# A change to a kernel

A Trainium2 kernel in raw Bass. Each change is traced through the code before it is run; then its result is given, and at the end why.

## The inputs

From the reference program:

~~~python
D_MODEL = 1024
BATCH = 1
SEQ = 128
DEPTH = 1
DEC_BATCH = 1
DEC_SEQ = 512
PAST_LEN = 256
GRID_W = 64
RET_HEADS = 4
RET_KD = D_MODEL // 8
RET_VD = D_MODEL // 4
RET_CHUNK = 128
DIFF_HEADS = 8
DIFF_HD = D_MODEL // 16
Q_BLOCK = 128
ROPE_BASE = 10000.0
N_GROUPS = 4
EXPERTS_PER_GROUP = 8
N_EXPERTS = N_GROUPS * EXPERTS_PER_GROUP
EXPERT_TOP_K = 2
EXPERT_FF = D_MODEL // 4
NORM_EPS = 1e-6
RET_QK_W = RET_HEADS * RET_KD
RET_V_W = RET_HEADS * RET_VD
DIFF_QK_W = DIFF_HEADS * 2 * DIFF_HD
DIFF_V_W = DIFF_HEADS * 2 * DIFF_HD
IN_WIDTHS = (RET_QK_W, RET_QK_W, RET_V_W, RET_V_W, DIFF_QK_W, DIFF_QK_W, DIFF_V_W, D_MODEL, D_MODEL)
IN_SPLITS = tuple(sum(IN_WIDTHS[:i + 1]) for i in range(len(IN_WIDTHS) - 1))
IN_W = sum(IN_WIDTHS)
kernel_name = 'hybrid_retention_diffattn_hmoe_diffusion_step'
F32 = jnp.float32
~~~

The reference program's inputs, by name, type and shape:

~~~text
x_prompt: float32 [1, 128, 1024]
x_sample: float32 [1, 512, 1024]
cache_diff_k: float32 [1, 1, 256, 8, 2, 64]
cache_diff_v: float32 [1, 1, 256, 8, 128]
state_ret_fwd: float32 [1, 1, 4, 128, 256]
state_ret_bwd: float32 [1, 1, 4, 128, 256]
c: float32 [1, 1024]
c_ctx: float32 [1024]
w_ada: float32 [1, 1024, 6144]
b_ada: float32 [1, 6144]
norm1_g: float32 [1, 1024]
norm2_g: float32 [1, 1024]
w_in: float32 [1, 1024, 8192]
ret_decay_fwd: float32 [1, 4]
ret_decay_bwd: float32 [1, 4]
ret_norm_g: float32 [1, 1024]
diff_lambda_q1: float32 [1, 64]
diff_lambda_k1: float32 [1, 64]
diff_lambda_q2: float32 [1, 64]
diff_lambda_k2: float32 [1, 64]
diff_subln_g: float32 [1, 128]
w_ret_o: float32 [1, 1024, 1024]
w_diff_o: float32 [1, 1024, 1024]
w_o: float32 [1, 1024, 1024]
router_group_w: float32 [1, 1024, 4]
router_group_b: float32 [1, 4]
router_expert_w: float32 [1, 1024, 32]
router_expert_b: float32 [1, 32]
moe_w_gate: float32 [1, 32, 1024, 256]
moe_w_up: float32 [1, 32, 1024, 256]
moe_w_down: float32 [1, 32, 256, 1024]
final_norm_g: float32 [1024]
~~~

## The kernel

This version passes the check below. Parts that the changes do not touch are left out, as marked.

~~~python
from contextlib import ExitStack
import numpy as np
import concourse.bass as bass
from concourse import mybir
F32 = mybir.dt.float32
F32R = mybir.dt.float32r
BF16 = mybir.dt.bfloat16
I32 = mybir.dt.int32
U32 = mybir.dt.uint32
ALU = mybir.AluOpType
ACT = mybir.ActivationFunctionType
AXX = mybir.AxisListType.X
P = 128
D = 1024
KC = D // P
HK = KC // 2
NT = 5
PT = NT - 1
N512 = 512
N256 = 256
RH, RK, RV = 4, 128, 256
AH, DH = 8, 64
CTX = 256
KEYS = 512 + CTX
GRP, EPG, NE, FF = 4, 8, 32, 256
BLK = 64
PAIRS = NE // 2
OVER = 20
SLOTS = (NE + OVER) * BLK
NPAIR = (NE + OVER) // 2
NOWHERE = 4096
EPS = 1e-6
BIG = 1e30
def host_constants():
# ... lines 35 to 55 left out
    at, off = 0, {}
# ... lines 57 to 74 left out
    at, roff = 0, {}
# ... lines 76 to 79 left out
def build(nc, a, o, coff, roff, nconst, nroute):
    ctx = ExitStack()
    with ctx:
        sem_names = {}
        def sem(name):
            s = ctx.enter_context(nc.semaphore(name))
            sem_names[name] = s
            return s
# ... lines 88 to 92 left out
        def at(kb, n, kb_end=None):
            v = arena[:, int(kb * KB):int(kb * KB) + n]
            return v
        def split_at(name, kb, k, n, dt=F32R):
            return nc.alloc_sbuf_tensor_at(name, [P, k, n], dt, offset=arena_base + int(kb * 1024))
        def tiles(kb, t, n):
            return at(kb, t * n).rearrange("p (t n) -> p t n", t=t)
# ... lines 100 to 128 left out
        sm, ks = at(70, N512), tiles(72, 2, N512)
# ... lines 130 to 144 left out
        x1 = tiles(0, NT, D)
# ... lines 146 to 152 left out
        h2 = [at(206, D), at(80, D)]
# ... lines 154 to 156 left out
        R = lambda k: route[:, roff[k][0]:roff[k][1]]
        rw = at(84, KC * 36).rearrange("p (k n) -> p k n", k=KC)
        rb = at(85.25, 36)
        w_gu = [at(k, KC * 2 * FF).rearrange("p (g k f) -> p g k f", k=KC, g=2) for k in (28, 52, 86, 138, 162, 118)]
        w_dn = [at(k, 2 * D).rearrange("p (k n) -> p k n", k=2) for k in (44, 68, 102, 110, 20)]
        w_dn.append(arena[:, 134 * KB:(134 + 48) * KB].rearrange("p (k n) -> p k n", k=2)[:, :, 0:D])
        xg, xgT = tiles(178, 2, D), [at(186 + 4 * i, D).rearrange("p (k n) -> p k n", k=KC) for i in range(2)]
# ... lines 164 to 171 stand in the diff
            def __call__(self, n, dt=F32):
                words = n if dt == F32 else n // 2
                v = at(self.kb, words)
# ... lines 175 to 179 left out
        early = Scratch(178, 186)
        g_max, g_top = early(NT), early(NT)
        g_eq, g_hot = by_tile(early(NT * GRP)), by_tile(early(NT * GRP))
        e_m, e_eq = by_tile(early(NT * NE)), by_tile(early(NT * NE))
# ... lines 184 to 190 stand in the diff
        late = Scratch(190, 198)
# ... lines 192 to 206 left out
        ov_cmp = over_tmp[:, 0:OVER // 2 * NE].rearrange("p (j e) -> p j e", j=OVER // 2)
# ... lines 208 to 214 stand in the diff
        neg_half = sb("neg_half", [P, 48])
# ... lines 216 to 222 left out
        masks = sb("masks", [P, 12 * P])
        ret_mask = masks[:, 0:RH * P].rearrange("p (h n) -> p h n", h=RH)
        q_dec = masks[:, RH * P:].rearrange("p (h n) -> p h n", h=8)
        rw_scaled = masks[:, 0:2 * KC * 36].rearrange("p (s k n) -> p s k n", s=2, k=KC)
        rw_shift = masks[:, 600:600 + KC * 36].rearrange("p (k n) -> p k n", k=KC)
        shift_sum = masks[:, 900:900 + 72].rearrange("p (s n) -> p s n", s=2)
# ... lines 229 to 234 stand in the diff
        var_e, ret_rstd = sb("var_e", [P, RH]), sb("ret_rstd", [P, RH])
# ... lines 236 to 238 left out
        ps = ctx.enter_context(nc.psum_tensor("ps", [P, 8, N512], F32))
        B = lambda i: ps[:, i, :]
        psf = ps[:].rearrange("p b n -> p (b n)")
# ... lines 242 to 246 left out
        y_dram = nc.dram_tensor("y_rows", [2 * NT * P, D], F32).ap()
        mod_dram = nc.dram_tensor("mod_rows_dram", [2, 6 * D], F32).ap()
# ... lines 249 to 253 left out
        UNITS = [(s, kh) for s in SECTIONS for kh in range(2)]
# ... lines 255 to 277 left out
        def unit(s, kh, after=()):
# ... lines 279 to 287 left out
        def section(s, after=()):
# ... lines 289 to 345 left out
        for s, hh, half in (("rg0", 0, None), ("rg0", 1, None), ("rg1", 0, 0), ("rg1", 1, 1)):
# ... lines 347 to 387 left out
        first = []
# ... lines 389 to 411 left out
        last = [("mm", "wo1", 0, 0), ("cv", len(UNITS) - 1), ("mm", "wo1", 1, 0), ("R", 0, 0), ("mm", "wo1", 2, 0), ("L", 0, 0),
# ... lines 413 to 496 left out
        act_set, dve_set, pool_set, pe_set = sem("act_set"), sem("dve_set"), sem("pool_set"), sem("pe_set")
        dve_chain, act_chain, pool_chain = sem("dve_chain"), sem("act_chain"), sem("pool_chain")
        ssq_ready, rstd_ready, xn_ready = sem("ssq_ready"), sem("rstd_ready"), sem("xn_ready")
# ... lines 500 to 513 left out
        st_h2 = [sem("st_h2_0"), sem("st_h2_1")]
        ld_x1, ld_route, ld_row2 = sem("ld_x1"), sem("ld_route"), sem("ld_row2")
        squares, roots, h2_ready, pe_x1t, x1t_read, pe_logits, pe_lb = (sem(x) for x in
            ("squares", "roots", "h2_ready", "pe_x1t", "x1t_read", "pe_logits", "pe_lb"))
        route_d, route_a, pe_rank, pe_table, idx_ready = (sem(x) for x in
# ... lines 519 to 526 stand in the diff
        (ov_free, ov_idx, ov_x, ov_w, ov_xt, ov_xr, ov_gu, ov_tanh, ov_half, ov_act, ov_aT, ov_ar, ov_dn, ov_y,
         ov_st) = (sem("ov_" + x) for x in ("free", "idx", "x", "w", "xt", "xr", "gu", "tanh", "half",
                                   "act", "aT", "ar", "dn", "y", "st"))
        ld_y = ld_x
        ov_take = sem("ov_take")
        x2_ready, fin_ready, ld_fin = (sem(x) for x in ("x2_ready", "fin_ready", "ld_fin"))
        fin_scaled, pe_sum = sem("fin_scaled"), sem("pe_sum")
        st_fin = sem("st_fin")
        n_freed = {"A": count["A"], "D": count["D"]}
# ... lines 536 to 542 left out
        def _(sp):
# ... lines 544 to 652 left out
            def load_gate_up(e, slot):
                for g, w in enumerate((a["moe_w_gate"], a["moe_w_up"])):
                    sp.dma_start(w_gu[slot][:, g, :, :], w[0, e].rearrange("(p k) f -> p k f", p=P)).then_inc(ld_gu[slot], 16)
            def load_down(e, slot):
                sp.dma_start(w_dn[slot], a["moe_w_down"][0, e].rearrange("(p k) n -> p k n", p=P)).then_inc(ld_dn[slot], 16)
            def load_expert(e, slot):
                load_gate_up(e, slot)
                load_down(e, slot)
            for e in plan:
# ... lines 662 to 676 left out
                elif e[0] == "N" and e[1] < NT - 2:
                    t = e[1]
                    sp.wait_ge(h2_ready, t + 1)
                    sp.dma_start(h2_dram[t * P:(t + 1) * P, :], h2[t % 2]).then_inc(st_h2[t % 2], 16)
# ... lines 681 to 685 left out
                elif e[0] == "att_end":
                    residual()
                    sp.dma_start(route, a["route"]).then_inc(ld_route, 16)
                    sp.dma_start(n2_row, a["norm2_g"][0].partition_broadcast(P)).then_inc(ld_route, 16)
                elif e[0] == "dense":
                    n = e[1]
                    item = dense[n]
                    if n in unit_end:
# ... lines 694 to 699 stand in the diff
                            load_expert(0, 0)
                        elif UNITS[i] == ("wd0", 1):
                            load_expert(1, 1)
# ... lines 703 to 726 left out
                    elif item == ("T4", "m", PT, 1):
                        sp.wait_ge(pe_dense, n + 1)
                        for i in range(2):
                            sp.dma_start(scale2[:, i, :], mod_dram[i, 4 * D:5 * D].partition_broadcast(P)).then_inc(ld_row2, 16)
                            sp.dma_start(shift2[:, i, :], mod_dram[i, 3 * D:4 * D].partition_broadcast(P)).then_inc(ld_row2, 16)
            sp.wait_ge(pe_logits, NT)
# ... lines 733 to 738 stand in the diff
                    load_gate_up(e + i, slot + i)
                sp.wait_ge(pe_dn, p + 1)
                for i in range(2):
                    load_down(e + i, slot + i)
            next_weights(0, 6, 0)
            next_weights(1, 8, 2)
# ... lines 745 to 764 stand in the diff
                        sp.wait_ge(ov_free, j + 1)
                        for i in range(2):
                            e = sp.value_load(ov_exp[0:1, bass.ds(2 * j + i, 1)], min_val=0, max_val=NE - 1)
                            for g, w in enumerate((a["moe_w_gate"], a["moe_w_up"])):
                                sp.dma_start(w_gu[i][:, g, :, :], w[0, bass.ds(e, 1)].rearrange("o (p k) f -> p (o k) f", p=P)).then_inc(ov_w, 16)
                            sp.dma_start(w_dn[i], a["moe_w_down"][0, bass.ds(e, 1)].rearrange("o (p k) n -> p (o k) n", p=P)).then_inc(ov_w, 16)
                        sp.wait_ge(ov_st, 16 * j + 16)
                        sp.sem_inc(ov_free, 1)
# ... lines 773 to 776 left out
            for t in range(NT):
                sp.dma_start(y1[:, t, :], y_dram[t * P:(t + 1) * P, :]).then_inc(ld_y[t], 16)
                sp.dma_start(y2[:, t, :], y_dram[(NT + t) * P:(NT + t + 1) * P, :]).then_inc(ld_y[t], 16)
# ... lines 780 to 787 stand in the diff
        @block.tensor
        def _(pe):
            ident = C("ident")
            pe.wait_ge(ld_const, 16)
            pe.wait_ge(dve_set, 1)
            pe.transpose(B(7)[:, 0:57], rows[0:57, :], ident[0:57, 0:57]).then_inc(pe_set, 1)
# ... lines 794 to 1103 left out
            def gathered(slot):
                for k in range(KC):
# ... lines 1106 to 1113 stand in the diff
                return mm
            def hidden(slot):
# ... lines 1116 to 1118 left out
            def down(slot, e0):
                for n in range(2):
                    for k in range(2):
                        for i in range(2):
                            mm = pe.matmul(B(5 + n)[BLK * i:BLK * (i + 1), :], act_aT[slot][:, k, BLK * i:BLK * (i + 1)],
                                           w_dn[e0 + i][:, k, n * N512:(n + 1) * N512], start=(k == 0), stop=(k == 1))
                return mm
            def pair_gathered(p, par, turn):
                pe.wait_ge(ld_xg[par], 16 * turn + 16)
                pe.wait_ge(xt_read, p)
                gathered(par).then_inc(pe_xt, 1)
            def pair(p, par, slot, turn, wturn, first=False, last=False):
                for i in range(2):
                    pe.wait_ge(ld_gu[slot + i], 32 * wturn + 32)
                pe.wait_ge(xt_read, p + 1)
                gate_up(par, slot, 2 + par).then_inc(pe_gu, 1)
                if first:
                    pe.wait_ge(route_d, 7)
                    places(B(7)[:, 64:], hot_rank_o, lambda x, i: by_block[:, x, :, :].rearrange("p v (n i) -> p i v n", i=2)[:, i, :, :],
                           3 * OVER // 2)
                if not last:
                    pair_gathered(p + 1, 1 - par, turn + par)
                pe.wait_ge(gu_act, p + 1)
                hidden(par).then_inc(pe_aT, 1)
                pe.wait_ge(aT_read, p + 1)
# ... lines 1144 to 1150 stand in the diff
            pe.wait_ge(ld_xg[0], 16)
            gathered(0).then_inc(pe_xt, 1)
            pair(0, 0, 0, 0, 0, first=True)
            pair(1, 1, 2, 0, 0)
            pair(2, 0, 4, 1, 0)
            with pe.Fori(0, (PAIRS - 6) // 2) as i:
# ... lines 1157 to 1191 stand in the diff
                    with pe.If(n_over > 2 * j):
# ... lines 1193 to 1196 left out
                        gate_up(0, 0, 2).then_inc(ov_gu, 1)
                        pe.wait_ge(ov_act, j + 1)
# ... lines 1199 to 1215 stand in the diff
            def link(ins):
                chain[0] += 1
                ins.then_inc(act_chain, 1)
                act.wait_ge(act_chain, chain[0])
            act.wait_ge(ld_rows, 16 * 7)
            act.activation(rows_t[0:16, :], rows[0:16, :], ACT.Tanh, scale=0.5).then_inc(act_set, 1)
            for t in range(NT):
                act.wait_ge(ld_x[t], 16)
                if t:
                    act.wait_ge(ssq_ready, t)
                act.activation(square_t, xn[:, t, :], ACT.Square, accum_out=ssq[:, t:t + 1]).then_inc(ssq_ready, 1)
            def decay_logs():
                act.wait_ge(dve_set, 3)
                act.activation(dec_e[:], dec_n[:], ACT.Exp, scale=-1.0).then_inc(act_set, 1)
                act.wait_ge(dve_set, 4)
                act.activation(dec_e[:], dec_n[:], ACT.Ln).then_inc(act_set, 1)
            def decay_tables():
                act.wait_ge(dve_set, 5)
# ... lines 1234 to 1240 left out
            def high_weights(i):
                act.wait_ge(ld_w[w_buf(i)], 16 * w_turn(i))
                act.copy(w_hi[w_buf(i)][:], w_raw[w_buf(i)]).then_inc(w_rounded, 1)
            def rows_of_chunk(c):
                act.wait_ge(pe_chunk, c + 1)
                if c >= 2:
                    act.wait_ge(pe_select, c - 1)
                act.copy(mod_rows[:, c % 2, :], B(6 + c % 2)).then_inc(chunk_rows, 1)
            def high_chunk(c):
                whole, high, _ = left["h"]
# ... lines 1251 to 1254 left out
                for k in (2 * c, 2 * c + 1):
                    cc = slice(k * P, (k + 1) * P)
                    for ts, i in ((slice(0, PT), 0), (slice(PT, NT), 1)):
                        ins = act.activation(high[:, ts, cc], whole[:, ts, cc], ACT.Identity, scale=mul1[:, k, i:i + 1], bias=modc[:, k, i:i + 1])
                    ins.then_inc(x_rounded, 1)
            def first_units():
# ... lines 1261 to 1268 stand in the diff
                high_weights(1)
                rows_of_chunk(2)
# ... lines 1271 to 1276 left out
                for t in range(NT):
                    act.wait_ge(pe_first, t + 2)
                    act.copy(rq[:, t, :], B(FIRST_BANK[t])).then_inc(rq_out, 1)
# ... lines 1280 to 1283 left out
            def dense_item(n):
# ... lines 1285 to 1340 left out
                dst = {"rk": rk, "rv": rv, "dq": dq, "dk": dk, "dv": dv, "wr": merge}[kind]
# ... lines 1342 to 1355 left out
            for e in plan:
# ... lines 1357 to 1396 left out
                elif e[0] == "E":
# ... lines 1398 to 1403 left out
                    for c in range(2):
                        act.activation(probs[:, c, 0:n], score[c][:, 0:n], ACT.Exp, bias=neg_mx[:, s % 2, c:c + 1],
                                       scale=DH ** -0.5, accum_out=den[:, s % 2, c:c + 1]).then_inc(exp_done, 1)
# ... lines 1407 to 1414 left out
                elif e[0] == "PV":
# ... lines 1416 to 1421 left out
                    act.activation(pv_square, pv_out, ACT.Square, scale=rden[:, s % 2, 0:1],
                                   accum_out=od_ss[:, t, h:h + 1]).then_inc(pv_read, 1)
# ... lines 1424 to 1429 left out
            for t in (NT - 2, NT - 1):
                act.wait_ge(h2_ready, t + 1)
                act.dma_start(h2_dram[t * P:(t + 1) * P, :], h2[t % 2]).then_inc(st_h2[t % 2], 16)
# ... lines 1433 to 1435 left out
            act.activation(hot_row[:, :, 1, :], hot_x, ACT.Copy, scale=R("place")).then_inc(route_a, 1)
            act.wait_ge(route_d, 3)
            act.activation(e_x, e_x, ACT.Exp).then_inc(route_a, 1)
            def pair(p, par):
                act.wait_ge(pe_xt, p + 1)
                for i in range(2):
                    ins = act.copy(xgT[par][:, 4 * i:4 * i + 4, :], B(i).rearrange("p (k n) -> p k n", k=4))
                ins.then_inc(xt_read, 1)
            def pair_gate(p, par):
                act.wait_ge(pe_gu, p + 1)
                act.activation(act_t[:, par, :], B(2 + par)[:, 0:FF], ACT.Tanh, scale=0.5).then_inc(gu_tanh, 1)
# ... lines 1447 to 1480 stand in the diff
                        act.wait_ge(ov_xt, j + 1)
                        for i in range(2):
                            ins = act.copy(xgT[0][:, 4 * i:4 * i + 4, :], B(i).rearrange("p (k n) -> p k n", k=4))
                        ins.then_inc(ov_xr, 1)
                        act.wait_ge(ov_gu, j + 1)
# ... lines 1486 to 1493 stand in the diff
                act.nop()
# ... lines 1495 to 1504 stand in the diff
        @block.vector
        def _(dve):
            chain = [0]
            def link(ins):
                chain[0] += 1
                ins.then_inc(dve_chain, 1)
                dve.wait_ge(dve_chain, chain[0])
            n_set = [0]
            def setp(ins):
                n_set[0] += 1
                ins.then_inc(dve_set, 1)
                dve.wait_ge(dve_set, n_set[0])
# ... lines 1517 to 1522 left out
            link(dve.tensor_copy(cols[:], B(7)[:, 16:57]))
# ... lines 1524 to 1532 stand in the diff
                dve.wait_ge(act_set, 2)
# ... lines 1534 to 1563 left out
            def low_chunk(c):
                whole, high, low = left["h"]
                for k in (2 * c, 2 * c + 1):
                    cc = slice(k * P, (k + 1) * P)
                    dve.wait_ge(x_rounded, k + 1)
                    for ts, i in ((slice(0, PT), 0), (slice(PT, NT), 1)):
                        ins = dve.tensor_scalar(whole[:, ts, cc], whole[:, ts, cc], mul1[:, k, i:i + 1], modc[:, k, i:i + 1], ALU.mult, ALU.add)
                    link(ins)
# ... lines 1572 to 1577 stand in the diff
                columns_of_chunk(0)
# ... lines 1579 to 1589 left out
            def ada_rows_out(r):
                dve.wait_ge(pe_ada, r * KC)
# ... lines 1592 to 1595 left out
                dst = modc[:, 16 * r:16 * r + 16, :].rearrange("p (j m) s -> p m j s", m=4)
# ... lines 1597 to 1599 left out
            def dense_item(n):
# ... lines 1601 to 1636 left out
                if kind in ("dq", "dk", "dv"):
                    dst = {"dq": dq, "dk": dk, "dv": dv}[kind]
# ... lines 1639 to 1683 left out
            def low_part(what, t, half):
                dve.wait_ge(x_rounded, split_n[(what, t, half)])
                c = slice(N512 * half, N512 * (half + 1))
                whole, high, low = left[what]
# ... lines 1688 to 1693 stand in the diff
                        ins = dve.scalar_tensor_tensor(out=scale2[:, i, :], in0=scale2[:, i, :], scalar=1.0, in1=n2_row,
# ... lines 1695 to 1698 left out
                if t < PT:
                    if t >= 2:
                        dve.wait_ge(st_h2[t % 2], 16 * (t // 2))
                    link(dve.scalar_tensor_tensor(out=h2[t % 2], in0=x1[:, t, :], scalar=rstd[:, t:t + 1],
                                                  in1=scale2[:, i, :], op0=ALU.mult, op1=ALU.mult))
                    dve.tensor_tensor(h2[t % 2], h2[t % 2], shift2[:, i, :], ALU.add).then_inc(h2_ready, 1)
# ... lines 1705 to 1835 left out
            def first_hit(eq, values, top, at_top, onehot, n):
                down = R("down32")[:, 0:n].unsqueeze(1).to_broadcast([P, NT, n])
# ... lines 1838 to 1859 left out
            dve.tensor_tensor(hot_rank, over_last(rk_s, BLK), ramp("ramp64", 2 * NT), ALU.is_equal).then_inc(route_d, 1)
            dve.tensor_tensor(hot_row[:, :, 2, :], hot_x, over_last(R("to_tile"), NE), ALU.mult).then_inc(route_d, 1)
            dve.wait_ge(pe_table, 1)
            link(dve.tensor_scalar(tile_f, B(5)[:, 0:PAIRS], float(P), float(NOWHERE), ALU.mult, ALU.add))
            dve.tensor_tensor(row_idx[:, 0:PAIRS], tile_f, B(5)[:, PAIRS:2 * PAIRS], ALU.add).then_inc(idx_ready, 1)
# ... lines 1865 to 1872 left out
            link(dve.tensor_tensor(w_tok[:, 1, :], w_tok[:, 0, :], e_x, ALU.mult))
# ... lines 1874 to 1879 stand in the diff
            link(dve.tensor_copy(cnt, B(4)[:, 0:NE]))
            link(dve.tensor_tensor(cmp9, over_last(cnt, 9), ramp("x64", NE), ALU.is_gt))
# ... lines 1882 to 1894 left out
            dve.tensor_tensor(hot_rank_o, over_last(place_o, BLK), ramp("ramp64", 2 * NT), ALU.is_equal)
# ... lines 1896 to 1908 left out
            def spare_places():
                dve.wait_ge(pe_table, 4)
# ... lines 1911 to 1917 stand in the diff
                ins.then_inc(wait[0], 1)
                dve.wait_ge(wait[0], wait[1])
                pairs_of = lambda v: v.rearrange("p (q k) -> p q k", k=2)
# ... lines 1921 to 1939 stand in the diff
                    pair(2 * i + par, par, i)
            for par in range(2):
                pair_act(PAIRS - 2 + par, par)
            for par in range(2):
# ... lines 1944 to 1950 stand in the diff
                        dve.wait_ge(ov_free, j + 1)
                        dve.tensor_copy(to_now[:], to_idx[:, bass.ds(j + PAIRS, 1)])
# ... lines 1953 to 1977 stand in the diff
            def link(ins):
                chain[0] += 1
# ... lines 1980 to 1989 stand in the diff
                    pool.wait_ge(dve_set, 6)
# ... lines 1991 to 2027 left out
            def inverse_root(t, done):
                link(pool.tensor_scalar(msq[:, t:t + 1], ssq[:, t:t + 1], 1.0 / D, EPS, ALU.mult, ALU.add))
                pool.tensor_tensor(rstd[:, t:t + 1], msq[:, t:t + 1], neg_half[:, 0:1], ALU.pow).then_inc(done, 1)
            for t in range(NT):
                pool.wait_ge(squares, t + 1)
# ... lines 2033 to 2036 left out
            pool.tensor_tensor(h2[PT % 2], h2[PT % 2], shift2[:, 1, :], ALU.add).then_inc(h2_ready, 1)
            pool.wait_ge(idx_ready, 1)
            pool.wait_ge(st_h2[0], 16 * 3)
            pool.wait_ge(st_h2[1], 16 * 2)
            last_row, last_place = pool.to_reg(NT * P - 1), pool.to_reg(2 * NT * P - 1)
            def rows_in(p):
                if p >= 2:
                    pool.wait_ge(pe_xt, p - 1)
# ... lines 2045 to 2065 stand in the diff
                    with pool.If(n_over > 2 * j):
                        pool.wait_ge(ov_idx, j + 1)
# ... lines 2068 to 2074 stand in the diff
                        pool.wait_ge(ov_st, 16 * j + 16)
                        pool.sem_inc(ov_take, 1)
# ... lines 2077 to 2080 left out
            for t in range(NT):
                pool.wait_ge(squares, NT + t + 1)
# ... lines 2083 to 2102 left out
~~~

## The check

Each version is built for the chip and then run in the instruction-level simulator with its race detector on. The run must end, and the outputs must be finite and agree with the reference within bounds. A version can fail by a data race, a semaphore race, a deadlock, NaN or inf, wrong values, a read of memory that it has not written, or a refusal by the build. The simulator fills memory that was never written with NaN and refuses most reads of bytes that still belong to an earlier tile.

## Change 1, to the kernel above

~~~diff
--- before.py
+++ after.py
@@ -164,8 +164,9 @@
         y_out = tiles(76, 2, D)
         act_t, act_s = tiles(198, 2, FF), tiles(200, 2, FF)
         act_a, act_aT = tiles(194, 2, FF), [at(196 + i, 2 * P).rearrange("p (k n) -> p k n", k=2) for i in range(2)]
-        g2_rows, fin_row = tiles(138, 2, D), at(146, D)
-        y1, y2 = tiles(28, NT, D), tiles(86, NT, D)
+        g2_latent, g2_diff, g2_of = at(202, D), at(206, D), at(154, D)
+        fin_row = at(162, D)
+        y1, y2 = tiles(28, NT, D), tiles(48, NT, D)
         class Scratch:
             def __init__(self, kb, end):
                 self.kb, self.end = kb, end
@@ -184,7 +185,7 @@
         e_top = early(NT)
         prod = early(2 * NT * NE)
         before_b, ones_b, any_b = early(P, BF16), early(P, BF16), early(NT * NE, BF16)
-        tile_f = early(PAIRS)
+        tile_f = at(84.75, PAIRS)
         first = Scratch(186, 190)
         hot_rank_f = first(2 * NT * BLK).rearrange("p (x n) -> p x n", n=BLK)
         hot_w = first(2 * NT * NE).rearrange("p (x n) -> p x n", n=NE)
@@ -208,7 +209,7 @@
         row_idx = sb("row_idx", [P, NPAIR], U32)
         idx_now = sb("idx_now", [P, 1], U32)
         to_idx, to_now = sb("to_idx", [P, NPAIR], U32), sb("to_now", [P, 1], U32)
-        w_slot = at(84, NPAIR)
+        w_slot, row_f, in_ctx = at(84, NPAIR), at(84.25, NPAIR), at(84.5, NPAIR)
         w_tok = sb("w_tok", [P, 2, NT])
         ov_exp, n_ov = sb("ov_exp", [P, OVER], I32), sb("n_ov", [P, 1], I32)
         ssq, msq, rstd = sb("ssq", [P, NT]), sb("msq", [P, NT]), sb("rstd", [P, NT])
@@ -229,6 +230,7 @@
         x1_square = masks[:, 1000:1000 + D // 2].bitcast(BF16)
         mul2 = masks[:, 980:980 + 2 * KC].rearrange("p (k s) -> p k s", k=KC)
         hot_rank_o = masks[:, 0:2 * NT * BLK].rearrange("p (x n) -> p x n", n=BLK)
+        last_hot = masks[:, 0:NT * P]
         own_block = masks[:, 1280:1280 + 2 * NT * OVER].rearrange("p (x n) -> p x n", n=OVER)
         by_block = masks[:, 640:640 + 2 * NT * 3 * OVER].rearrange("p (x v n) -> p x v n", v=3, n=OVER)
         bn_s, bn_a = sb("bn_s", [P, RH, 6]), sb("bn_a", [P, RH, 2])
@@ -519,8 +521,8 @@
             ("route_d", "route_a", "pe_rank", "pe_table", "idx_ready"))
         ld_gu, ld_dn = [sem(f"ld_gu{i}") for i in range(6)], [sem(f"ld_dn{i}") for i in range(6)]
         ld_xg = [sem("ld_xg0"), sem("ld_xg1")]
-        pe_xt, xt_read, pe_gu, gu_tanh, gu_act, pe_aT, aT_read, pe_dn, y_a, y_d = (sem(x) for x in
-            ("pe_xt", "xt_read", "pe_gu", "gu_tanh", "gu_act", "pe_aT", "aT_read", "pe_dn", "y_a", "y_d"))
+        pe_xt, xt_read, pe_gu, gu_tanh, gu_act, pe_aT, aT_read, pe_dn, g2_made, y_d = (sem(x) for x in
+            ("pe_xt", "xt_read", "pe_gu", "gu_tanh", "gu_act", "pe_aT", "aT_read", "pe_dn", "g2_made", "y_d"))
         x1_scaled = sem("x1_scaled")
         gu_half, w_prep = sem("gu_half"), sem("w_prep")
         st_y = [sem("st_y0"), sem("st_y1")]
@@ -694,6 +696,9 @@
                         i = unit_end[n]
                         if 4 < i + 2 < len(UNITS):
                             load_w(i + 2)
+                        if 6 <= i < 6 + 2 * NT:
+                            sp.wait_ge(pool_set, 2)
+                            sp.dma_start(y_dram[(i - 6) * P:(i - 5) * P, :], h2[0]).then_inc(st_fin, 16)
                         if UNITS[i] == ("wr0", 0):
                             load_router()
                         elif UNITS[i] == ("wd0", 0):
@@ -733,6 +738,9 @@
             load_down(4, 4)
             sp.wait_ge(idx_ready, 1)
             load_gate_up(4, 4)
+            sp.wait_ge(st_h2[0], 16 * 3)
+            for i, row in enumerate((g2_latent, g2_diff)):
+                sp.dma_start(row, mod_dram[i, 5 * D:6 * D].partition_broadcast(P)).then_inc(ld_fin, 16)
             def next_weights(p, e, slot):
                 sp.wait_ge(pe_gu, p + 1)
                 for i in range(2):
@@ -745,20 +753,29 @@
             with sp.Fori(0, (PAIRS - 8) // 2) as i:
                 next_weights(2 * i + 3, 4 * i + 10, 0)
                 next_weights(2 * i + 4, 4 * i + 12, 2)
-            next_weights(PAIRS - 5, NE - 6, 0)
+            for e, slot in ((NE - 6, 4), (NE - 5, 5)):
+                load_expert(e, slot)
+            sp.wait_ge(pe_gu, PAIRS - 4)
+            for i in range(2):
+                load_gate_up(NE - 4 + i, i)
             sp.wait_ge(pe_gu, PAIRS - 3)
-            for e, slot in ((NE - 4, 2), (NE - 3, 3), (NE - 2, 4), (NE - 1, 5)):
-                load_gate_up(e, slot)
+            for half in range(2):
+                ks = slice(HK * half, HK * half + HK)
+                for i in range(2):
+                    for g, w in enumerate((a["moe_w_gate"], a["moe_w_up"])):
+                        sp.dma_start(w_gu[2 + i][:, g, ks, :], w[0, NE - 2 + i].rearrange("(p k) f -> p k f", p=P)[:, ks, :]).then_inc(ld_gu[2 + i], 16)
+            sp.wait_ge(pe_dn, PAIRS - 4)
+            for i in range(2):
+                load_down(NE - 4 + i, i)
             sp.wait_ge(pe_dn, PAIRS - 3)
-            for e, slot in ((NE - 4, 2), (NE - 3, 3), (NE - 2, 4), (NE - 1, 5)):
-                load_down(e, slot)
-            sp.wait_ge(pe_gu, PAIRS - 1)
             for i in range(2):
-                sp.dma_start(g2_rows[:, i, :], mod_dram[i, 5 * D:6 * D].partition_broadcast(P)).then_inc(ld_fin, 16)
+                load_down(NE - 2 + i, 2 + i)
+            sp.wait_ge(pe_gu, PAIRS - 2)
             sp.dma_start(fin_row, a["final_norm_g"].partition_broadcast(P)).then_inc(ld_fin, 16)
             n_over = sp.value_load(n_ov[0:1, 0:1], min_val=0, max_val=OVER)
+            sp.wait_ge(pe_dn, PAIRS - 1)
             for par in range(2):
-                sp.wait_ge(st_y[par], 16 * PAIRS // 2)
+                sp.wait_ge(st_y[par], 16 * (PAIRS // 2 - par))
             with sp.If(n_over > 0):
                 with sp.Fori(0, OVER // 2) as j:
                     with sp.If(n_over > 2 * j):
@@ -780,8 +797,8 @@
             for t in range(NT):
                 sp.wait_ge(fin_ready, t + 1)
                 dst = o["out_p"][0] if t == PT else o["out_s"][0][t * P:(t + 1) * P, :]
-                sp.dma_start(dst, y2[:, t, :]).then_inc(st_fin, 16)
-            sp.wait_ge(st_fin, 16 * NT)
+                sp.dma_start(dst, y1[:, t, :]).then_inc(st_fin, 16)
+            sp.wait_ge(st_fin, 16 * 3 * NT)
             sp.wait_ge(st_ret, 16 * 2)
             sp.wait_ge(st_kv[0], 16 * 2)
             sp.wait_ge(st_kv[1], 16 * 2)
@@ -1106,8 +1123,8 @@
                     mm = pe.transpose(B(k // 4)[:, (k % 4) * P:(k % 4 + 1) * P],
                                       xg[:, slot, :].rearrange("p (q k) -> p k q", k=KC)[:, k, :], ident)
                 return mm
-            def gate_up(slot, e0, bank_at):
-                for k in range(KC):
+            def gate_up(slot, e0, bank_at, ks=range(KC)):
+                for k in ks:
                     for i in range(2):
                         mm = pe.matmul(B(bank_at)[BLK * i:BLK * (i + 1), :].rearrange("p (g f) -> p g f", g=2), xgT[slot][:, k, BLK * i:BLK * (i + 1)],
                                        w_gu[e0 + i][:, :, k, :], start=(k == 0), stop=(k == KC - 1))
@@ -1144,7 +1161,6 @@
                 for i in range(2):
                     pe.wait_ge(ld_dn[slot + i], 16 * wturn + 16)
                 if not first:
-                    pe.wait_ge(y_a, p)
                     pe.wait_ge(y_d, p)
                 down(par, slot).then_inc(pe_dn, 1)
             pe.wait_ge(idx_ready, 1)
@@ -1157,35 +1173,34 @@
                 pair(2 * i + 3, 1, 0, i + 1, i + 1)
                 pair(2 * i + 4, 0, 2, i + 2, i + 1)
             h = PAIRS // 2 - 1
-            pair(PAIRS - 3, 1, 0, h - 1, h - 1)
+            pair(PAIRS - 3, 1, 4, h - 1, 1)
             a_p, b_p = PAIRS - 2, PAIRS - 1
-            for i in (2, 3):
+            for i in (0, 1):
                 pe.wait_ge(ld_gu[i], 32 * h)
             pe.wait_ge(xt_read, a_p + 1)
-            gate_up(0, 2, 2).then_inc(pe_gu, 1)
+            gate_up(0, 0, 2).then_inc(pe_gu, 1)
             pair_gathered(b_p, 1, h)
             pe.wait_ge(gu_act, a_p + 1)
             hidden(0).then_inc(pe_aT, 1)
-            for i in (4, 5):
-                pe.wait_ge(ld_gu[i], 64)
             pe.wait_ge(xt_read, b_p + 1)
-            gate_up(1, 4, 3).then_inc(pe_gu, 1)
+            for half in range(2):
+                for i in (2, 3):
+                    pe.wait_ge(ld_gu[i], 32 * (h + half))
+                mm = gate_up(1, 2, 3, range(HK * half, HK * half + HK))
+            mm.then_inc(pe_gu, 1)
             pe.wait_ge(aT_read, a_p + 1)
-            for i in (2, 3):
+            for i in (0, 1):
                 pe.wait_ge(ld_dn[i], 16 * h)
-            pe.wait_ge(y_a, a_p)
             pe.wait_ge(y_d, a_p)
-            down(0, 2).then_inc(pe_dn, 1)
+            down(0, 0).then_inc(pe_dn, 1)
             pe.wait_ge(gu_act, b_p + 1)
             hidden(1).then_inc(pe_aT, 1)
             pe.wait_ge(aT_read, b_p + 1)
-            for i in (4, 5):
-                pe.wait_ge(ld_dn[i], 32)
-            pe.wait_ge(y_a, b_p)
+            for i in (2, 3):
+                pe.wait_ge(ld_dn[i], 16 * h)
             pe.wait_ge(y_d, b_p)
-            down(1, 4).then_inc(pe_dn, 1)
+            down(1, 2).then_inc(pe_dn, 1)
             n_over = pe.value_load(n_ov[0:1, 0:1], min_val=0, max_val=OVER)
-            pe.wait_ge(y_a, PAIRS)
             pe.wait_ge(y_d, PAIRS)
             with pe.If(n_over > 0):
                 with pe.Fori(0, OVER // 2) as j:
@@ -1199,17 +1214,27 @@
                         hidden(0).then_inc(ov_aT, 1)
                         pe.wait_ge(ov_ar, j + 1)
                         down(0, 0).then_inc(ov_dn, 1)
+                        pe.wait_ge(ov_y, j + 1)
+                        pe.sem_inc(ov_take, 1)
                     with pe.Else():
                         pe.nop()
             with pe.Else():
                 pe.nop()
-            for t in range(2, NT):
+            def last_rows(t):
+                for n in range(2):
+                    pe.matmul(B(2 * t % 8 + n), last_hot[:, t * P:(t + 1) * P], y_out[:, 1, n * N512:(n + 1) * N512], start=True, stop=False)
+            def second_rows(t):
                 pe.wait_ge(ld_y[t], 16 + 32)
                 for n in range(2):
-                    c = slice(n * N512, (n + 1) * N512)
-                    pe.matmul(B(2 * t - 4 + n), ident, y1[:, t, c], start=True, stop=False)
-                    mm = pe.matmul(B(2 * t - 4 + n), ident, y2[:, t, c], start=False, stop=True)
+                    mm = pe.matmul(B(2 * t % 8 + n), ident, y2[:, t, n * N512:(n + 1) * N512], start=False, stop=True)
                 mm.then_inc(pe_sum, 1)
+            for t in range(PT):
+                last_rows(t)
+            for t in range(PT):
+                second_rows(t)
+            pe.wait_ge(x2_ready, 1)
+            last_rows(PT)
+            second_rows(PT)
         @block.scalar
         def _(act):
             chain = [0]
@@ -1261,8 +1286,8 @@
                 for t in range(NT):
                     act.wait_ge(pe_xnT, 2 * t + 1)
                     act.copy(left["h"][0][:, t, 0:N512], B(FIRST_BANK[2 * t % 4])).then_inc(xnT_a, 1)
+                rows_of_chunk(0)
                 high_weights(0)
-                rows_of_chunk(0)
                 high_chunk(0)
                 rows_of_chunk(1)
                 high_chunk(1)
@@ -1447,34 +1472,23 @@
             def pair_hidden(p, par):
                 act.wait_ge(pe_aT, p + 1)
                 act.copy(act_aT[par], B(4)[:, 0:2 * P].rearrange("p (k n) -> p k n", k=2)).then_inc(aT_read, 1)
-            def pair_rows(p, par, turn, first=False):
-                act.wait_ge(pe_dn, p + 1)
-                if not first:
-                    act.wait_ge(st_y[par], 16 * turn)
-                act.copy(y_out[:, par, 0:N512], B(5)).then_inc(y_a, 1)
-            def whole(p, par, turn, first=False, last=False):
+            def whole(p, par):
                 pair_gate(p, par)
-                if not last:
-                    pair(p + 1, 1 - par)
+                pair(p + 1, 1 - par)
                 pair_hidden(p, par)
-                pair_rows(p, par, turn, first=first)
             pair(0, 0)
-            whole(0, 0, 0, first=True)
-            whole(1, 1, 0, first=True)
+            whole(0, 0)
+            whole(1, 1)
             with act.Fori(1, PAIRS // 2 - 1) as i:
                 for par in range(2):
-                    whole(2 * i + par, par, i)
+                    whole(2 * i + par, par)
             h = PAIRS // 2 - 1
             pair_gate(2 * h, 0)
             pair(2 * h + 1, 1)
             pair_hidden(2 * h, 0)
             pair_gate(2 * h + 1, 1)
-            pair_rows(2 * h, 0, h)
             pair_hidden(2 * h + 1, 1)
-            pair_rows(2 * h + 1, 1, h)
             n_over = act.value_load(n_ov[0:1, 0:1], min_val=0, max_val=OVER)
-            act.wait_ge(st_y[0], 16 * PAIRS // 2)
-            act.wait_ge(st_y[1], 16 * PAIRS // 2)
             with act.If(n_over > 0):
                 with act.Fori(0, OVER // 2) as j:
                     with act.If(n_over > 2 * j):
@@ -1486,8 +1500,6 @@
                         act.activation(act_t[:, 0, :], B(2)[:, 0:FF], ACT.Tanh, scale=0.5).then_inc(ov_tanh, 1)
                         act.wait_ge(ov_aT, j + 1)
                         act.copy(act_aT[0], B(4)[:, 0:2 * P].rearrange("p (k n) -> p k n", k=2)).then_inc(ov_ar, 1)
-                        act.wait_ge(ov_dn, j + 1)
-                        act.copy(y_out[:, 0, 0:N512], B(5)).then_inc(ov_y, 1)
                     with act.Else():
                         act.nop()
             with act.Else():
@@ -1495,10 +1507,10 @@
             def scaled_out(t):
                 act.wait_ge(roots, NT + t + 1)
                 act.wait_ge(fin_scaled, t + 1)
-                act.activation(y2[:, t, :], y2[:, t, :], ACT.Copy, scale=rstd[:, t:t + 1]).then_inc(fin_ready, 1)
+                act.activation(y1[:, t, :], y1[:, t, :], ACT.Copy, scale=rstd[:, t:t + 1]).then_inc(fin_ready, 1)
             for t in range(NT):
                 act.wait_ge(x2_ready, t + 1)
-                act.activation(y1[:, t, :], x1[:, t, :], ACT.Square, accum_out=ssq[:, t:t + 1]).then_inc(squares, 1)
+                act.activation(y2[:, t, :], x1[:, t, :], ACT.Square, accum_out=ssq[:, t:t + 1]).then_inc(squares, 1)
                 if t:
                     scaled_out(t - 1)
             scaled_out(NT - 1)
@@ -1524,9 +1536,10 @@
             link(dve.tensor_scalar(cols[:, 16:24], cols[:, 16:24], 0.5, None, ALU.mult))
             link(dve.tensor_scalar(cols[:, 24:25], cols[:, 24:25], 0.8, None, ALU.mult))
             setp(dve.tensor_scalar(ccol[:, :, 0:2], B(7)[:, 0:16].rearrange("p (s k) -> p k s", s=2), 0.5, None, ALU.mult))
-            dve.wait_ge(rstd_ready, 1)
-            for t in range(NT):
+            def normalised(t):
+                dve.wait_ge(rstd_ready, t + 1)
                 dve.tensor_scalar(xn[:, t, :], xn[:, t, :], rstd[:, t:t + 1], None, ALU.mult).then_inc(xn_ready, 1)
+            normalised(0)
             def decay_logs():
                 dve.wait_ge(ld_small, 16 * 7)
                 setp(dve.scalar_tensor_tensor(out=dec_n[:], in0=dec[:], scalar=-1.0, in1=dec[:], op0=ALU.mult, op1=ALU.max))
@@ -1572,6 +1585,8 @@
                     dve.tensor_tensor(low[:, :, cc], whole[:, :, cc], high[:, :, cc].bitcast(F32), ALU.subtract).then_inc(x_split, 1)
             def first_units():
                 for t in range(NT):
+                    if t + 1 < NT:
+                        normalised(t + 1)
                     dve.wait_ge(pe_xnT, 2 * t + 2)
                     dve.tensor_copy(left["h"][0][:, t, N512:D], B(FIRST_BANK[(2 * t + 1) % 4])).then_inc(xnT_d, 1)
                 low_weights(0)
@@ -1688,6 +1703,7 @@
                 dve.tensor_tensor(low[:, t, c], whole[:, t, c], high[:, t, c].bitcast(F32), ALU.subtract).then_inc(x_split, 1)
             def router_input(t):
                 if t == 0:
+                    dve.wait_ge(st_fin, 16 * 2 * NT)
                     dve.wait_ge(ld_route, 16 * 6)
                     dve.wait_ge(ld_row2, 16 * 4)
                     for i in range(2):
@@ -1874,6 +1890,8 @@
             w_x = w_tok[:].rearrange("p k t -> p (k t)")
             dve.tensor_tensor(hot_rank_f, over_last(rk_s, BLK), ramp("ramp64", 2 * NT), ALU.is_equal)
             dve.tensor_tensor(hot_w, hot_x, over_last(w_x, NE), ALU.mult).then_inc(route_d, 1)
+            link(dve.tensor_tensor(row_f[:, 0:PAIRS], tile_f, B(5)[:, PAIRS:2 * PAIRS], ALU.add))
+            link(dve.tensor_scalar(in_ctx[:, 0:PAIRS], row_f[:, 0:PAIRS], float(PT * P) - 0.5, None, ALU.is_gt))
             dve.wait_ge(pe_rank, 2)
             for x in pads:
                 dve.memset(x[:, 0:16], 0.0)
@@ -1911,7 +1929,14 @@
                 n = OVER // 2
                 dve.tensor_scalar(row_idx[:, PAIRS:NPAIR], B(7)[:, 64:64 + n], float(NOWHERE), None, ALU.add)
                 dve.tensor_scalar(to_idx[:, PAIRS:NPAIR], B(7)[:, 64 + n:64 + 2 * n], float(NOWHERE), None, ALU.add)
-                link(dve.tensor_scalar(w_slot[:, PAIRS:NPAIR], B(7)[:, 64 + 2 * n:64 + 3 * n], 0.5, None, ALU.mult))
+                dve.tensor_scalar(w_slot[:, PAIRS:NPAIR], B(7)[:, 64 + 2 * n:64 + 3 * n], 0.5, None, ALU.mult)
+                link(dve.tensor_scalar(in_ctx[:, PAIRS:NPAIR], B(7)[:, 64:64 + n], float(PT * P - NOWHERE) - 0.5, None, ALU.is_gt))
+                for j in range(2 * NT):
+                    ins = dve.tensor_scalar(last_hot[:, j * BLK:(j + 1) * BLK], R("ramp64"), row_f[:, PAIRS - 1:PAIRS], float(-BLK * j),
+                                            ALU.subtract, ALU.is_equal)
+                link(ins)
+                dve.wait_ge(ld_fin, 32)
+                link(dve.tensor_tensor(g2_diff, g2_diff, g2_latent, ALU.subtract))
             def silu_up(src, par, wait, done, column):
                 ins = dve.scalar_tensor_tensor(out=act_s[:, par, :], in0=act_t[:, par, :], scalar=1.0, in1=src[:, 0:FF],
                                                op0=ALU.add, op1=ALU.mult)
@@ -1921,19 +1946,29 @@
                 dve.scalar_tensor_tensor(out=act_a[:, par, :].rearrange("p (k q) -> p q k", k=2), in0=pairs_of(act_s[:, par, :]),
                                          scalar=w_slot[:, bass.ds(column, 1)], in1=pairs_of(src[:, FF:2 * FF]),
                                          op0=ALU.mult, op1=ALU.mult).then_inc(done, 1)
+            def gate_row(column, made):
+                dve.scalar_tensor_tensor(out=g2_of, in0=g2_diff, scalar=in_ctx[:, bass.ds(column, 1)], in1=g2_latent,
+                                         op0=ALU.mult, op1=ALU.add).then_inc(g2_made, 1)
+                dve.wait_ge(g2_made, made)
+            def gated_rows(par):
+                return dve.tensor_tensor(y_out[:, par, :], psf[:, 5 * N512:7 * N512], g2_of, ALU.mult)
             def pair_rows(p, par, turn, first=False):
+                if not (first and par == 0):
+                    dve.wait_ge(y_d, p)
+                gate_row(p, p + 1)
                 dve.wait_ge(pe_dn, p + 1)
                 if not first:
                     dve.wait_ge(st_y[par], 16 * turn)
-                dve.tensor_copy(y_out[:, par, N512:D], B(6)).then_inc(y_d, 1)
+                gated_rows(par).then_inc(y_d, 1)
             def pair_act(p, par):
                 dve.wait_ge(gu_tanh, p + 1)
                 silu_up(B(2 + par), par, (gu_half, p + 1), gu_act, p)
             def pair(p, par, turn, first=False):
                 pair_act(p, par)
+                if first and par == 0:
+                    spare_places()
                 pair_rows(p, par, turn, first=first)
             pair(0, 0, 0, first=True)
-            spare_places()
             pair(1, 1, 0, first=True)
             with dve.Fori(1, PAIRS // 2 - 1) as i:
                 for par in range(2):
@@ -1944,7 +1979,7 @@
                 pair_rows(PAIRS - 2 + par, par, PAIRS // 2 - 1)
             n_over = dve.value_load(n_ov[0:1, 0:1], min_val=0, max_val=OVER)
             dve.wait_ge(st_y[0], 16 * PAIRS // 2)
-            dve.wait_ge(st_y[1], 16 * PAIRS // 2)
+            dve.wait_ge(y_d, PAIRS)
             with dve.If(n_over > 0):
                 with dve.Fori(0, OVER // 2) as j:
                     with dve.If(n_over > 2 * j):
@@ -1953,25 +1988,21 @@
                         dve.tensor_copy(idx_now[:], row_idx[:, bass.ds(j + PAIRS, 1)]).then_inc(ov_idx, 1)
                         dve.wait_ge(ov_tanh, j + 1)
                         silu_up(B(2), 0, (ov_half, j + 1), ov_act, j + PAIRS)
+                        gate_row(j + PAIRS, j + PAIRS + 1)
                         dve.wait_ge(ov_dn, j + 1)
-                        dve.tensor_copy(y_out[:, 0, N512:D], B(6)).then_inc(ov_y, 1)
+                        gated_rows(0).then_inc(ov_y, 1)
                     with dve.Else():
                         dve.nop()
             with dve.Else():
                 dve.nop()
             dve.wait_ge(ld_fin, 16 * 3)
             for t in range(NT):
-                if t < 2:
-                    dve.wait_ge(ld_y[t], 16 + 32)
-                    link(dve.tensor_tensor(y1[:, t, :], y1[:, t, :], y2[:, t, :], ALU.add))
-                    both = y1[:, t, :]
-                else:
-                    dve.wait_ge(pe_sum, t - 1)
-                    both = psf[:, (2 * t - 4) * N512:(2 * t - 2) * N512]
-                link(dve.tensor_tensor(y1[:, t, :], both, g2_rows[:, 1 if t == PT else 0, :], ALU.mult))
-                dve.tensor_tensor(x1[:, t, :], x1[:, t, :], y1[:, t, :], ALU.add).then_inc(x2_ready, 1)
+                dve.wait_ge(ld_y[t], 16 + 32)
+                link(dve.tensor_tensor(x1[:, t, :], x1[:, t, :], y1[:, t, :], ALU.add))
+                dve.wait_ge(pe_sum, t + 1)
+                dve.tensor_tensor(x1[:, t, :], x1[:, t, :], psf[:, (2 * t % 8) * N512:(2 * t % 8 + 2) * N512], ALU.add).then_inc(x2_ready, 1)
                 dve.wait_ge(x2_ready, t + 1)
-                dve.tensor_tensor(y2[:, t, :], x1[:, t, :], fin_row, ALU.mult).then_inc(fin_scaled, 1)
+                dve.tensor_tensor(y1[:, t, :], x1[:, t, :], fin_row, ALU.mult).then_inc(fin_scaled, 1)
         @block.gpsimd
         def _(pool):
             chain = [0]
@@ -1980,10 +2011,13 @@
                 ins.then_inc(pool_chain, 1)
                 pool.wait_ge(pool_chain, chain[0])
             pool.memset(bias_rows, 0.0).then_inc(pool_set, 1)
-            pool.wait_ge(ssq_ready, NT)
-            link(pool.tensor_scalar(msq[:], ssq[:], 1.0 / D, EPS, ALU.mult, ALU.add))
-            pool.wait_ge(dve_set, 1)
-            pool.tensor_tensor(rstd[:], msq[:], neg_half[:, 0:NT], ALU.pow).then_inc(rstd_ready, 1)
+            pool.memset(h2[0], 0.0).then_inc(pool_set, 1)
+            for t in range(NT):
+                pool.wait_ge(ssq_ready, t + 1)
+                link(pool.tensor_scalar(msq[:, t:t + 1], ssq[:, t:t + 1], 1.0 / D, EPS, ALU.mult, ALU.add))
+                if t == 0:
+                    pool.wait_ge(dve_set, 1)
+                pool.tensor_tensor(rstd[:, t:t + 1], msq[:, t:t + 1], neg_half[:, 0:1], ALU.pow).then_inc(rstd_ready, 1)
             def keys(u):
                 dirn, t = UPDATES[u]
                 if u == 0:
@@ -2045,21 +2079,22 @@
                 pool.indirect_dma_start(xg[:, p % 2, :], None, h2_dram, bass.IndirectOffsetOnAxis(ap=row_idx[:, p:p + 1], axis=0),
                                         bounds_check=last_row, oob_is_err=False).then_inc(ld_xg[p % 2], 16)
             def rows_out(p):
-                pool.wait_ge(y_a, p + 1)
                 pool.wait_ge(y_d, p + 1)
                 pool.indirect_dma_start(y_dram, bass.IndirectOffsetOnAxis(ap=to_idx[:, p:p + 1], axis=0), y_out[:, p % 2, :], None,
                                         bounds_check=last_place, oob_is_err=False).then_inc(st_y[p % 2], 16)
             rows_in(0)
             rows_in(1)
             pool.wait_ge(idx_ready, 2)
+            pool.wait_ge(st_fin, 16 * 2 * NT)
             for p in range(PAIRS):
                 if p + 2 < PAIRS:
                     rows_in(p + 2)
-                rows_out(p)
+                if p + 1 < PAIRS:
+                    rows_out(p)
             pool.sem_inc(ov_free, 1)
             pool.wait_ge(pe_xt, PAIRS)
             for par in range(2):
-                pool.wait_ge(st_y[par], 16 * PAIRS // 2)
+                pool.wait_ge(st_y[par], 16 * (PAIRS // 2 - par))
             n_over = pool.value_load(n_ov[0:1, 0:1], min_val=0, max_val=OVER)
             with pool.If(n_over > 0):
                 with pool.Fori(0, OVER // 2) as j:
@@ -2068,7 +2103,7 @@
                         pool.sem_inc(ov_take, 1)
                         pool.indirect_dma_start(xg[:, 0, :], None, h2_dram, bass.IndirectOffsetOnAxis(ap=idx_now[:], axis=0),
                                                 bounds_check=last_row, oob_is_err=False).then_inc(ov_x, 16)
-                        pool.wait_ge(ov_y, 2 * j + 2)
+                        pool.wait_ge(ov_y, j + 1)
                         pool.sem_inc(ov_take, 1)
                         pool.indirect_dma_start(y_dram, bass.IndirectOffsetOnAxis(ap=to_now[:], axis=0), y_out[:, 0, :], None,
                                                 bounds_check=last_place, oob_is_err=False).then_inc(ov_st, 16)
~~~

### Trace

1. Hunks in order.
- Layout: `g2_latent` 202-206 KB, `g2_diff` 206-210, `g2_of` 154-158, `fin_row` 162-166, `y1` 28-48, `y2` 48-68. `tile_f`, `row_f` and `in_ctx` join the 84 KB area. `last_hot` is masks 0:640.
- Semaphores: `y_a` is dropped, `g2_made` added.
- SP: ten zero stores into `y_dram` on `st_fin`; gate rows loaded early; the last experts use other slots, with pair 15's gate/up load split in halves; store waits change; output comes from `y1`.
- PE: `gate_up` takes `ks`; the tail is rewritten; `ov_take` gains an increment; `last_rows`/`second_rows` are added.
- ACT: `pair_rows` removed, one order swapped, final buffers swapped.
- DVE: `normalised` per tile, `row_f`/`in_ctx`, `last_hot`, gating of all 1024 columns, a new final sum.
- Pool: `memset(h2[0])`, `rstd` per tile, `rows_out` skips the last pair.

2. Zero stores. `6 <= i < 6 + 2 * NT` gives i = 6..15, rows 0 to 1279, ten stores, 160 counts. DVE waits `st_fin` at 160 before `h2[0]` is rewritten, and Pool waits 160 before its scatters. Output stores add 80, and the final wait is 16*3*5 = 240. Both are full totals. Other users of 206-210 KB in the dense phase are left out.

3. Gate rows. `h2[0]` holds tiles 0, 2, 4, so three stores; SP waits `st_h2[0]` at 48 before loading 206 KB. DVE waits `ld_fin` at 32. The third increment, `fin_row`, is issued after `pe_gu` 14, far beyond that wait, so only two DMAs can meet it. `fin_row` lies in `w_gu[4]`, last read by pair 13; `pe_gu` 14 is pair 13's gate_up. That closes.

4. The row table: is `row_f` safe? It reads `B(5)` on DVE after a `route_d` increment. The PE lines that follow that increment are left out, so a bank clash there cannot be settled. Pair 0's `down` writes B5 only after `gu_act`, which DVE issues later. `tile_f` at 84.75 KB covers 64 bytes, clear of `in_ctx` (84.5 plus 104 bytes) and of `rb` at 85.25.

5. `last_hot` shares masks with `hot_rank_o`. PE reads `hot_rank_o` in `places` of pair 0, and `spare_places` first waits `pe_table` 4. With `ramp64 - row_f == -64j`, column 64j+r is hot where row_f = 64j+r. j = 0 gives rows 0-63 and j = 9 gives 576-639. An unused slot has 4096 and matches none. Moving `spare_places` ahead of `pair_rows(0)` is free of a cycle: PE issues `places` before it needs anything beyond `gu_act` 1.

6. Weight slots. Pairs 0, 3, 5, 7, 9, 11 use slot 0; pairs 1, 4, 6, 8, 10, 12 use slot 2; pair 2 uses slot 4. SP's Fori has 4 trips: i=0 loads experts 10, 12; i=3 loads 22-23 into slot 0 and 24-25 into slot 2. Next come 26, 27 into slots 4, 5, after `pe_dn` 11, so pair 2 is finished. PE's pair 13 uses slot 4 with `wturn` 1: `ld_gu` 64, `ld_dn` 32. Both match.

7. Pair 14: experts 28, 29 into slots 0, 1 after `pe_gu` 12 (pair 11). The seventh load brings `ld_gu[0]` to 224 = 32*7. The downs follow `pe_dn` 12 and give 112 = 16*7. That agrees.

8. Pair 15: experts 30, 31 into slots 2, 3 after `pe_gu` 13. Six earlier loads leave `ld_gu[2]` at 192. Then SP issues, for half 0, g=0 and g=1 (+32), and for half 1, g=0 and g=1 (+32), all `.then_inc(ld_gu[2 + i], 16)`, with no wait between the halves. PE waits `32 * (h + half)`: 224, then 256. Can 224 be met by anything but half 0's two DMAs?

9. Four DMAs on one semaphore are in flight together. The Trainium skill, "DMA: Bandwidth & Descriptors", states that when in-flight DMAs share a semaphore, early engine completions of a later one can fill the count, and that completion is not FIFO per issuing engine. Thus half 0's `g=1` may stand at 8 of 16 while half 1's `g=0` has given 8, and 224 is reached with weights for k = 0..3 not all landed. Nothing on PE or SP orders half 1's issue after the 224 wait. `ld_gu[3]` has the same shape. The 256 wait is a full total and is sound, but the first half's matmuls have already read `w_gu[2][:, :, k, :]`.

10. Does any other wait hold the first half back? The lines before it wait `gu_act`, `pe_xt` and `xt_read`, none tied to those DMAs. The wait at 224 is the only guard. Earlier waits on `ld_gu` differ: each reload is gated on `pe_gu` of the pair that consumed the previous load or of a later pair, so increments of two turns never mix.

11. Scatter counts. `rows_out` runs for p = 0..14: `st_y[0]` reaches 128, `st_y[1]` 112, matching `16 * (PAIRS // 2 - par)`. `pair_rows(15)` waits 16*7 = 112. `y_d` has 16 increments. Before `gate_row`, `y_d` p orders the previous read of `g2_of`.

12. Overflow: `g2_made` is j+17 after 16 pair increments. `ov_y` now has one increment per turn, and Pool and PE wait j+1. No printed line waits on `ov_take`. ACT no longer touches `y_out`, so its removed store waits guarded nothing that remains.

13. Final sum. Banks `2t%8`: t=0 uses 0,1; t=3 uses 6,7; t=4 reuses 0,1 after `x2_ready` 1, which follows DVE's read. `last_rows` reads `y_out[:,1]` after `y_d` 16. `y1`/`y2` loads cover slots 0 and 1, whose last pair is 14; `pe_dn` 15 closes that. The Square output overwrites `y2[t]` only after `pe_sum`.

14. Start. `normalised(t+1)` is issued before DVE waits `pe_xnT` 2t+2, so PE's next transposes are fed. Pool's `rstd` column waits `ssq_ready` t+1. No cycle appears in the printed lines.

15. Weighing: the one fault standing on printed lines is the partial wait at 224 on `ld_gu[2]` and `ld_gu[3]`, which half 1's increments can also meet. It is present on every schedule as an ambiguous wait, even where the data happens to arrive in time. The unseen B5 use in step 4 is only a possibility. The forecast is that the race detector reports a semaphore race there.

Verdict before the run: it fails with a semaphore race (chance of passing: 18 in 100).

### Result

The version failed with a semaphore race.

~~~text
SemaphoreRace: PE (I-5615) waits for semaphore $204 ld_gu2 >= 224, which can be met by SP (I-480) (incremented it to 208), SP (I-481) (incremented it to 224) and also by SP (I-484) (incremented it to 240), SP (I-485) (incremented it to 256): on hardware the wait may pass after either.
~~~

## Trying a fix

Steps 8 and 9 found this: PE's wait for `ld_gu2 >= 224` expects SP's I-480 and I-481, and I-484 and I-485 can also meet it. `ld_gu[3]` has the same slip. Half 1 needs its own count; `st_fin` is idle then, at 160.

~~~diff
--- before.py
+++ after.py
@@ -764,5 +764,5 @@
                 for i in range(2):
                     for g, w in enumerate((a["moe_w_gate"], a["moe_w_up"])):
-                        sp.dma_start(w_gu[2 + i][:, g, ks, :], w[0, NE - 2 + i].rearrange("(p k) f -> p k f", p=P)[:, ks, :]).then_inc(ld_gu[2 + i], 16)
+                        sp.dma_start(w_gu[2 + i][:, g, ks, :], w[0, NE - 2 + i].rearrange("(p k) f -> p k f", p=P)[:, ks, :]).then_inc(st_fin if half else ld_gu[2 + i], 16)
             sp.wait_ge(pe_dn, PAIRS - 4)
             for i in range(2):
@@ -799,5 +799,5 @@
                 dst = o["out_p"][0] if t == PT else o["out_s"][0][t * P:(t + 1) * P, :]
                 sp.dma_start(dst, y1[:, t, :]).then_inc(st_fin, 16)
-            sp.wait_ge(st_fin, 16 * 3 * NT)
+            sp.wait_ge(st_fin, 16 * (3 * NT + 4))
             sp.wait_ge(st_ret, 16 * 2)
             sp.wait_ge(st_kv[0], 16 * 2)
@@ -1185,6 +1185,9 @@
             pe.wait_ge(xt_read, b_p + 1)
             for half in range(2):
-                for i in (2, 3):
-                    pe.wait_ge(ld_gu[i], 32 * (h + half))
+                if half:
+                    pe.wait_ge(st_fin, 16 * (2 * NT + 4))
+                else:
+                    for i in (2, 3):
+                        pe.wait_ge(ld_gu[i], 32 * h)
                 mm = gate_up(1, 2, 3, range(HK * half, HK * half + HK))
             mm.then_inc(pe_gu, 1)
~~~

`ld_gu[2]` and `ld_gu[3]` now end at 224, so only half 0 meets those waits. Half 1 takes `st_fin` from 160 to 224. The waits for 160 precede pair 13's `pe_gu`, and the output stores follow PE's wait for 224, so no other increment can meet either; the last total is 304. No semaphore is added. The risk is a second fault that the first hid, in the shared banks, the final sum or left-out lines. Chance of passing: 72 in 100.

The patched version passed the check.

The run confirms that the separate count removes the race for both slots, and that the 304 total is met; the patched version was not run on a chip. The patch cures the fault. The split, its overlap and the semaphore count stay. Its price is a third use of `st_fin`: the semaphore already counted the zero stores and the output stores, and the new wait for 224 is sound only while the output stores stay behind it or behind the increments that it counts, and the waits for 160 only while the load stays behind them or behind the increments that they count. SP issues half 1 after `pe_gu` 13, which is pair 12's gate_up and not pair 13's; the waits for 160 come before that too, since DVE passes its wait before it makes the routing and Pool passes its wait before it gathers the rows of pair 2. A semaphore of its own for half 1 would also do, where one is free.

## Why change 1 failed

The deciding rule comes from the message and from the Trainium skill, "DMA: Bandwidth & Descriptors": in-flight DMAs that share a semaphore can fill each other's count. By that page a chip could run the k = 0..3 matmuls on weights that have not landed (not run).

Before the change, pair 15's gate/up weights came as one whole load per slot, and PE waited for the full total on `ld_gu[4]` and `ld_gu[5]`.

The trace in hindsight. The forecast before the run was right. Steps 8 and 9 decided it, with the base of 192 and no wait between the halves. The message confirms the counts for `ld_gu2`; that `ld_gu[3]` has the same shape follows from the code.

Step 10 is false in one detail: PE increments `pe_xt` and does not wait on it. The nearest printed PE waits before the 224 wait are on `ld_gu[0]`, `ld_gu[1]`, `xt_read`, `ld_xg[1]` and `gu_act`. None of them is tied to the split DMAs, so the conclusion of the step stands.

Step 12 is true in "No printed line waits on `ov_take`": the printed lines only increment it. Any wait on it stands in left-out lines, so its balance was never shown.

Step 2 and step 4 rested on left-out lines (other users of `h2[0]`, PE after `route_d`). The patched version leaves those lines unchanged and passed, which settles both doubts for the check, not for the chip.

To carry over. When one load is split so that compute can start on its first part, check whether both parts increment the same semaphore while in flight; a wait that counts only the first part can be met by the later part, unless the later part's increments are ordered after that wait or after the increments that it counts.
